# A change to a kernel

A Trainium2 kernel in Tile. Each change is traced through the code before it is run; then its result is given, and at the end why.

## The inputs

From the reference program:

~~~python
D_MODEL = 1024
BATCH = 1
SEQ = 256
DEPTH = 1
EPS = 1e-6
NEG_INF = -1e30
FORCE_SCORE = 1e9
ROPE_THETA = 500000.0
Q_BLOCK = 128
A_HEADS = 8
A_KV_HEADS = 2
A_HEAD_DIM = 64
A_ROPE_DIM = A_HEAD_DIM // 4
CMP_LEN = 32
CMP_STRIDE = 16
CMP_HIDDEN = 256
SLC_LEN = 64
SLC_TOPK = 16
WINDOW = 512
A_WIDTH = A_HEADS * A_HEAD_DIM
A_KV_WIDTH = A_KV_HEADS * A_HEAD_DIM
B_HEADS = 8
Q_LORA = 256
KV_LORA = 128
B_NOPE = 64
B_ROPE = 32
B_V = 64
B_QK = B_NOPE + B_ROPE
B_WIDTH = B_HEADS * B_V
MIX_WIDTH = A_WIDTH + B_WIDTH
IN_SIZES = (A_WIDTH, A_KV_WIDTH, A_KV_WIDTH, A_KV_WIDTH, A_KV_WIDTH, A_KV_WIDTH, A_KV_WIDTH,
            3 * A_HEADS, Q_LORA, KV_LORA, B_ROPE)
IN_WIDTH = sum(IN_SIZES)
P_HEADS = 8
N_KEYS = 128
N_EXPERTS = N_KEYS * N_KEYS
P_KEY_DIM = 256
P_TOPK = 16
P_CHUNK = 128
kernel_name = 'hybrid_nsa_mla_peer_layer'
~~~

The reference program's inputs, by name, type and shape:

~~~text
x: float32 [1, 256, 1024]
positions: int32 [1, 256]
norm1_gain: float32 [1, 1024]
w_in: float32 [1, 1024, 1720]
nsa_q_gain: float32 [1, 64]
nsa_kc_gain: float32 [1, 64]
nsa_ks_gain: float32 [1, 64]
nsa_kw_gain: float32 [1, 64]
cmp_pos: float32 [1, 32, 64]
cmp_k_w1: float32 [1, 2048, 256]
cmp_k_w2: float32 [1, 256, 64]
cmp_v_w1: float32 [1, 2048, 256]
cmp_v_w2: float32 [1, 256, 64]
mla_q_lora_gain: float32 [1, 256]
mla_w_uq: float32 [1, 256, 768]
mla_kv_lora_gain: float32 [1, 128]
mla_w_ukv: float32 [1, 128, 1024]
mla_q_gain: float32 [1, 96]
mla_k_gain: float32 [1, 96]
out_gain_a: float32 [1, 512]
out_gain_b: float32 [1, 512]
w_out: float32 [1, 1024, 1024]
norm2_gain: float32 [1, 1024]
peer_w_q: float32 [1, 1024, 2048]
peer_sub_keys: float32 [1, 8, 2, 128, 128]
peer_u: float32 [1, 16384, 1024]
peer_v: float32 [1, 16384, 1024]
~~~

## The kernel

This version passes the check below. Parts that the changes do not touch are left out, as marked.

~~~python
import numpy as np
import concourse.bacc as _bacc
import concourse.bass as bass
import concourse.tile as tile
from concourse import mybir
from concourse.bass_utils import run_bass_kernel_spmd
F32 = mybir.dt.float32
F32R = mybir.dt.float32r
F16 = mybir.dt.float16
BF16 = mybir.dt.bfloat16
I32 = mybir.dt.int32
U32 = mybir.dt.uint32
AF = mybir.ActivationFunctionType
ALU = mybir.AluOpType
AX = mybir.AxisListType
PSUM = bass.MemoryType.PSUM
EPS = 1e-6
NEG = -1e30
LOWEST = -3e38
ROPE_THETA = 500000.0
GSCALE = 32768.0
MAGIC = 12582912.0
TWO_PI = 6.283185307179586
PI_DOWN = 3.1415925025939941
C_ID = 0
C_SEL = 128
C_BLK = 256
C_CMN = 264
C_CM1 = 296
C_INV = 328
C_IOTA = 344
C_TRI = 472
C_I16 = 600
C_ONE = 616
C_N = 617
P_G1 = 0
P_G2 = 8
P_OG = 16
P_QL = 24
P_KVL = 26
P_POS = 27
P_N = 43
R_Q = 0
R_KS = 64
R_KW = 128
R_KC = 192
R_BQ = 256
R_BK = 352
R_N = 448
WIN_GROUPS = (256, 184, 256, 256, 256, 256, 256)
def _constants():
    c = np.zeros((128, C_N), np.float32)
    p = np.arange(128)
# ... lines 54 to 60 left out
    for tt in range(2):
        t = tt * 128 + p
        for n in range(16):
            ok = (16 * n + 31 <= t) if n < 15 else np.zeros(128, bool)
            c[:, C_CMN + tt * 16 + n] = np.where(ok, 0.0, NEG if n < 15 else LOWEST)
            c[:, C_CM1 + tt * 16 + n] = ok
    c[:, C_INV:C_INV + 16] = (ROPE_THETA ** (-np.arange(0, 32, 2) / 32)).astype(np.float32)
# ... lines 68 to 72 left out
def body(tc, nc, ap, dbg=None):
    V, A, T, G, S = nc.vector, nc.scalar, nc.tensor, nc.gpsimd, nc.sync
    def tap(name, src):
        if dbg and name in dbg:
            S.dma_start(out=ap["dbg_" + name], in_=src)
    from contextlib import ExitStack
    with ExitStack() as ctx:
        pool = lambda name, bufs, **k: ctx.enter_context(tc.tile_pool(name=name, bufs=bufs, **k))
# ... lines 81 to 86 left out
        big = tc.alloc_tile_pool(name="big", bufs=1)
        def slot(i, name, dt=F32):
            return big.tile([128, 4096], dt, tag="b%d" % i, name=name)
        class Ring:
            def __init__(self, ap, size, n):
                self.ap, self.size, self.n, self.i = ap, size, n, 0
            def __call__(self, w=None):
                o = (self.i % self.n) * self.size
                self.i += 1
                return self.ap[:, o:o + (w or self.size)]
        def bank(name):
            return ps.tile([128, 512], F32, tag="ps", name=name)
        def raw(name):
            return rawp.tile([128, 1024], F32, tag="raw", name=name)
        def small(shape, name, dt=F32, bufs=None):
            return sm.tile(shape, dt, tag=name, name=name, bufs=bufs or 2)
        def mm3(out, ahi, alo, bhi, blo, start, stop):
            T.matmul(out, lhsT=ahi, rhs=bhi, start=start, stop=False)
            T.matmul(out, lhsT=ahi, rhs=blo, start=False, stop=False)
            T.matmul(out, lhsT=alo, rhs=bhi, start=False, stop=stop)
        def rsqrt(out, ss, n, p=128, m=1):
            x = small([128, 16], "rs_x")[:p, :m]
            y = small([128, 16], "rs_y")[:p, :m]
            t = small([128, 16], "rs_t")[:p, :m]
            V.tensor_scalar(x, ss, 1.0 / n, EPS, op0=ALU.mult, op1=ALU.add)
            V.tensor_scalar(y.bitcast(U32), x.bitcast(U32), 1, None, op0=ALU.logical_shift_right)
            V.tensor_scalar(y.bitcast(I32), y.bitcast(I32), -1.0, float(0x5F3759DF), op0=ALU.mult, op1=ALU.add)
            V.tensor_scalar(x, x, -0.5, None, op0=ALU.mult)
            for i in range(3):
                o = out if i == 2 else y
                V.tensor_tensor(t, y, y, op=ALU.mult)
                V.tensor_tensor(t, t, x, op=ALU.mult)
                V.scalar_tensor_tensor(o, t, 1.5, y, op0=ALU.add, op1=ALU.mult)
        fe = slot(0, "fe")
        r_tsf = Ring(fe[:, 0:1024], 512, 2)
# ... lines 122 to 129 left out
        for tt in range(2):
            S.dma_start(out=x[:, tt, :], in_=ap["x"][tt * 128:(tt + 1) * 128, :])
        con = cst.tile([128, C_N], F32, name="con")
        A.dma_start(out=con, in_=ap["con"])
        pp = cst.tile([128, P_N], F32, name="pp")
        A.dma_start(out=pp, in_=ap["pp"])
        ident = con[:, C_ID:C_ID + 128]
        one = con[:, C_ONE:C_ONE + 1]
        posi = cst.tile([128, 3], I32, name="posi")
        G.memset(posi, 0)
        for tt in range(2):
# ... lines 141 to 143 left out
        offs = np.cumsum([0] + [8 * g for g in WIN_GROUPS])
        def split_pack(src, i, w, name):
            d = slot(i, name + "s", F32R)
            hi, lo = d[:, :8 * w], d[:, 2048:2048 + 8 * w]
            for q in range(2):
                r = raw(name)[:, :4 * w]
                cs = slice(q * 4 * w, (q + 1) * 4 * w)
                S.dma_start(out=r, in_=src[:, cs])
                A.activation(out=hi[:, cs], in_=r, func=AF.Copy)
                V.tensor_tensor(lo[:, cs], r, hi[:, cs].bitcast(F32), op=ALU.subtract)
            return (hi.rearrange("p (k n) -> p k n", k=8), lo.rearrange("p (k n) -> p k n", k=8))
        def win_pack(gi, i):
            return split_pack(ap["win"][:, offs[gi]:offs[gi + 1]], i, WIN_GROUPS[gi], "win%d" % gi)
        def transposed_split(src, gain_col, dst):
            for tt in range(2):
                for kk in range(2):
# ... lines 160 to 164 left out
                    V.tensor_tensor(f, b.rearrange("p (k n) -> p k n", k=4),
                                    pp[:, gain_col + kk * 4:gain_col + kk * 4 + 4, None].broadcast_to((128, 4, 128)), op=ALU.mult)
                    h = dst[:, kk * 4:kk * 4 + 4, 0, tt * 128:(tt + 1) * 128]
                    A.activation(out=h, in_=f, func=AF.Copy)
                    V.tensor_tensor(dst[:, kk * 4:kk * 4 + 4, 1, tt * 128:(tt + 1) * 128], f, h.bitcast(F32), op=ALU.subtract)
        def norm_rows(src, name):
            ss = small([128, 2], name + "_ss")
            rs = small([128, 2], name + "_rs")
            xs = xs1.rearrange("p (t d) -> p t d", t=2)
            for tt in range(2):
                A.activation(out=xs[:, tt, :], in_=src[:, tt, :], func=AF.Square, accum_out=ss[:, tt:tt + 1])
            rsqrt(rs, ss, 1024.0, 128, 2)
            for tt in range(2):
                V.tensor_scalar(xs[:, tt, :], src[:, tt, :], rs[:, tt:tt + 1], None, op0=ALU.mult)
            return xs
        xnT = cst.tile([128, 8, 2, 256], F32R, name="xnT", tag="xT")
# ... lines 181 to 184 left out
        posf = cst.tile([128, 3], F32, name="posf")
# ... lines 186 to 189 left out
        V.tensor_scalar(kf, ang, 1.0 / TWO_PI, None, op0=ALU.mult)
        V.tensor_scalar(kf, kf, MAGIC, None, op0=ALU.add)
        V.tensor_scalar(kf, kf, MAGIC, None, op0=ALU.subtract)
        c1 = 6.28125
        c2 = float(np.float32(round((TWO_PI - c1) * 2 ** 20) / 2 ** 20))
        c3 = float(np.float32(TWO_PI - c1 - c2))
        for c in (c1, c2, c3):
            V.scalar_tensor_tensor(ang, kf, -c, ang, op0=ALU.mult, op1=ALU.add)
        V.tensor_scalar(ang, ang, PI_DOWN, -PI_DOWN, op0=ALU.min, op1=ALU.max)
        A.activation(out=sinf, in_=ang, func=AF.Sin)
        V.scalar_tensor_tensor(kf, ang, -1.0, ang, op0=ALU.mult, op1=ALU.max)
        V.tensor_scalar(kf, kf, -1.0, TWO_PI / 4, op0=ALU.mult, op1=ALU.add)
        A.activation(out=cosf, in_=kf, func=AF.Sin)
        V.tensor_scalar(ang, sinf, -1.0, None, op0=ALU.mult)
        nsin = ang
        def rotate(X, H, half, col, step, p=128, dst=None):
            cv = cosf[:p, col * 16:(col + 1) * 16:step][:, None, None, :].broadcast_to((p, H, 2, half))
            sv = sinf[:p, col * 16:(col + 1) * 16:step][:, None, :].broadcast_to((p, H, half))
            nv = nsin[:p, col * 16:(col + 1) * 16:step][:, None, :].broadcast_to((p, H, half))
            t1 = r_rt1(H * 2 * half)[:p].rearrange("p (h a f) -> p h a f", h=H, a=2)
            t2 = r_rt2(H * 2 * half)[:p].rearrange("p (h a f) -> p h a f", h=H, a=2)
            Xv = X.rearrange("p h (a f) -> p h a f", a=2)
            D = Xv if dst is None else dst.rearrange("p h (a f) -> p h a f", a=2)
            V.tensor_tensor(t1, Xv, cv, op=ALU.mult)
            V.tensor_tensor(t2[:, :, 0, :], Xv[:, :, 1, :], nv, op=ALU.mult)
            V.tensor_tensor(t2[:, :, 1, :], Xv[:, :, 0, :], sv, op=ALU.mult)
            V.tensor_tensor(D, t1, t2, op=ALU.add)
        wsm = slot(5, "wsm")
        wuq = wsm[:, 0:1536].rearrange("p (k n) -> p k n", k=2)
# ... lines 219 to 224 left out
        A.dma_start(out=wsm[:, 0:2560], in_=ap["wu"])
        rows = ap["rows"].tensor
        A.dma_start(out=gA[:, 0:8, :], in_=bass.AP(tensor=rows, offset=R_Q, ap=[[0, 128], [0, 8], [1, 64]]))
        A.dma_start(out=gA[:, 8:10, :], in_=bass.AP(tensor=rows, offset=R_KS, ap=[[0, 128], [0, 2], [1, 64]]))
        A.dma_start(out=gA[:, 10:12, :], in_=bass.AP(tensor=rows, offset=R_KW, ap=[[0, 128], [0, 2], [1, 64]]))
        A.dma_start(out=gB, in_=bass.AP(tensor=rows, offset=R_KC, ap=[[0, 128], [1, 256]]))
        A.dma_start(out=w2, in_=ap["w2"])
# ... lines 232 to 245 left out
        for tt in range(2):
# ... lines 247 to 263 left out
            rotate(krg[:, None, :], 1, 16, tt, 1, dst=rkr[:, tt, None, :])
            A.activation(out=gate[:, tt, :], in_=b[:, 416:440], func=AF.Exp, scale=-1.0)
            V.tensor_scalar(gate[:, tt, :], gate[:, tt, :], 1.0, None, op0=ALU.add)
            V.reciprocal(gate[:, tt, :], gate[:, tt, :])
            bt = bank("lowT")
# ... lines 269 to 287 left out
        for v in range(2):
            for ch in range(2):
                for g in range(2):
                    V.tensor_tensor(blk[:, v, ch * 8:ch * 8 + 8, g, 0:15],
                                    kv6[:, v, g, ch:ch + 15, :, 0].rearrange("p n c -> p c n"),
                                    pp[:, P_POS + ch * 8:P_POS + ch * 8 + 8, None].broadcast_to((128, 8, 15)), op=ALU.add)
        qkB = slot(4, "qkB")
        qTb = qkB[:, 0:2048].rearrange("p (h t) -> p h t", h=8)
# ... lines 296 to 299 left out
        vB = ring.tile([128, 1024], F32, tag="hi", name="vB").rearrange("p (t n) -> p t n", t=2)
# ... lines 301 to 304 left out
        for tt in range(2):
            tsl = slice(tt * 128, (tt + 1) * 128)
            ssq = small([128, 16], "b_ss")
            rb = small([128, 16], "b_rs")
# ... lines 309 to 317 left out
            for i in range(2):
                A.activation(out=sqb[:, i * 384:(i + 1) * 384], in_=bq[i][:, :384], func=AF.Square)
            V.tensor_reduce(out=ssq[:, 0:8], in_=sqb.rearrange("p (h d) -> p h d", h=8), axis=AX.X, op=ALU.add)
            sqk = r_sq()
            A.activation(out=sqk, in_=bk, func=AF.Square)
            V.tensor_reduce(out=ssq[:, 8:16], in_=sqk.rearrange("p (h d) -> p h d", h=8), axis=AX.X, op=ALU.add)
            V.tensor_scalar(ssq[:, 8:16], ssq[:, 8:16], krss[:, tt:tt + 1], None, op0=ALU.add)
            rsqrt(rb, ssq, 96.0, 128, 16)
            for i in range(2):
                V.tensor_tensor(qn[:, i * 4:(i + 1) * 4, :], bq[i][:, :384].rearrange("p (h d) -> p h d", h=4),
                                rb[:, i * 4:(i + 1) * 4, None].broadcast_to((128, 4, 96)), op=ALU.mult)
            V.tensor_tensor(kn[:, :, 0:64], bk.rearrange("p (h d) -> p h d", h=8), rb[:, 8:16, None].broadcast_to((128, 8, 64)), op=ALU.mult)
            V.tensor_tensor(kn[:, :, 64:96], rkr[:, tt, None, :].broadcast_to((128, 8, 32)), rb[:, 8:16, None].broadcast_to((128, 8, 32)), op=ALU.mult)
            G.tensor_tensor(qn, qn, gBQ[:, None, :].broadcast_to((128, 8, 96)), op=ALU.mult)
            G.tensor_tensor(kn[:, :, 0:64], kn[:, :, 0:64], gBK[:, None, 0:64].broadcast_to((128, 8, 64)), op=ALU.mult)
            rotate(qn[:, :, 64:96], 8, 16, tt, 1)
            for src, dst in ((kn, kTb), (qn, qTb)):
# ... lines 335 to 340 left out
        for nm_, gi, i, c0 in (("aq", 3, 3, 0), ("aq", 4, 2, 256), ("ak", 5, 3, 0), ("ak", 6, 2, 256)):
            hi, lo = win_pack(gi, i)
            for tt in range(2):
                tsl = slice(tt * 128, (tt + 1) * 128)
                if c0 == 0:
                    aps[nm_, tt] = bank(nm_)
# ... lines 347 to 349 left out
        for tt in range(2):
            tsl = slice(tt * 128, (tt + 1) * 128)
            bq, bk = aps["aq", tt], aps["ak", tt]
            ssq = small([128, 12], "a_ss")
# ... lines 354 to 356 left out
            A.activation(out=vA[:, tt, :], in_=bk[:, 256:512], func=AF.Copy)
            V.tensor_reduce(out=ssq, in_=sqb.rearrange("p (h d) -> p h d", h=12), axis=AX.X, op=ALU.add)
            rsqrt(rb, ssq, 64.0, 128, 12)
            V.tensor_tensor(qa[:, 0:8, :], bq.rearrange("p (h d) -> p h d", h=8), rb[:, 0:8, None].broadcast_to((128, 8, 64)), op=ALU.mult)
            V.tensor_tensor(qa[:, 8:12, :], bk[:, 0:256].rearrange("p (h d) -> p h d", h=4), rb[:, 8:12, None].broadcast_to((128, 4, 64)), op=ALU.mult)
            V.tensor_tensor(qa, qa, gA, op=ALU.mult)
            rotate(qa[:, :, 0:16], 12, 8, tt, 2)
# ... lines 364 to 383 left out
        A.activation(out=hg, in_=bh[:, :256].rearrange("p (v f n) -> p v f n", v=2, f=2), func=AF.Gelu_apprx_tanh)
# ... lines 385 to 390 left out
        Z = cm[:64, 3456:3584]
# ... lines 392 to 396 left out
        A.activation(out=kc, in_=b2[:64, 0:64], func=AF.Square, accum_out=ssc)
        rsqrt(rsc, ssc, 64.0, 64, 1)
        A.activation(out=vc, in_=b2[:64, 64:128], func=AF.Copy)
# ... lines 400 to 406 left out
        T.matmul(b3[:, 64:128], lhsT=con[:64, C_SEL:C_SEL + 128], rhs=vc, start=True, stop=True)
        V.tensor_tensor(VCb, b3[:, 64:128][:, None, :].broadcast_to((128, 8, 64)),
                        con[:, C_BLK:C_BLK + 8, None].broadcast_to((128, 8, 64)), op=ALU.mult)
        mixs = slot(7, "mix", F32R)
        mixT = mixs.rearrange("p (c s t) -> p c s t", c=8, s=2)
        ro = cst.tile([128, 2, 2], F32, name="ro")
        ev = [0]
        def evac(dst, src):
            ev[0] ^= 1
            if ev[0]:
                A.activation(out=dst, in_=src, func=AF.Copy)
            else:
                V.tensor_copy(dst, src)
        def finish(o, tt, ab):
            tsl = slice(tt * 128, (tt + 1) * 128)
            ov = o.rearrange("p (c t) -> p c t", c=4)
            s2 = r_sq().rearrange("p (c t) -> p c t", c=4)
            A.activation(out=s2, in_=ov, func=AF.Square)
            f = r_tsf().rearrange("p (c t) -> p c t", c=4)
            V.tensor_tensor(f, ov, pp[:, P_OG + ab * 4:P_OG + ab * 4 + 4, None].broadcast_to((128, 4, 128)), op=ALU.mult)
            h = mixT[:, ab * 4:ab * 4 + 4, 0, tsl]
            A.activation(out=h, in_=f, func=AF.Copy)
            V.tensor_tensor(mixT[:, ab * 4:ab * 4 + 4, 1, tsl], f, h.bitcast(F32), op=ALU.subtract)
            b = bank("o_ss")
            for c in range(4):
# ... lines 432 to 434 left out
        PT = slot(3, "PT")
        for tt in (1, 0):
            nk = 128 * (tt + 1)
            hb = 512 // nk
            nkc = tt + 1
            tsl = slice(tt * 128, (tt + 1) * 128)
            oB = acc.tile([128, 512], F32, tag="acc", name="oB")
            for hp in range(8 // hb):
# ... lines 443 to 445 left out
                for hh in range(hb):
                    T.matmul(bs[:, hh, :], lhsT=qTb[:96, h0 + hh, tsl], rhs=kTb[:96, h0 + hh, :nk], start=(hh == 0), stop=False)
                T.matmul(bs[:, :, nk - 128:nk], lhsT=idb, rhs=trim[:, None, :].broadcast_to((128, hb, 128)), start=False, stop=True)
                nm = small([128, 4], "nmB")
                su = small([128, 4], "suB")
                V.tensor_reduce(out=nm[:, :hb], in_=bs, axis=AX.X, op=ALU.max, negate=True)
                P = Pt[:, (hp % 4) * 512:(hp % 4 + 1) * 512].rearrange("p (h n) -> p h n", h=hb)
                for hh in range(hb):
                    A.activation(out=P[:, hh, :], in_=bs[:, hh, :], func=AF.Exp, bias=nm[:, hh:hh + 1], accum_out=su[:, hh:hh + 1])
                V.reciprocal(su[:, :hb], su[:, :hb])
                for hh in range(hb):
# ... lines 457 to 465 left out
                for hh in range(hb):
                    h = h0 + hh
                    for c in range(nkc):
                        T.matmul(oB[(h % 2) * 64:(h % 2) * 64 + 64, (h // 2) * 128:(h // 2 + 1) * 128],
                                 lhsT=vB[:, c, h * 64:(h + 1) * 64], rhs=ptv[:, hh, c, :],
                                 start=(h < 2 and c == 0), stop=(h >= 6 and c == nkc - 1))
            finish(oB, tt, 1)
        for tt in (1, 0):
            nk = 128 * (tt + 1)
            nkc = tt + 1
            tsl = slice(tt * 128, (tt + 1) * 128)
            oA = acc.tile([128, 512], F32, tag="acc", name="oA")
            b = bank("sC")
# ... lines 479 to 483 left out
            V.tensor_tensor(pc, b[:, 0:256].rearrange("p (m n) -> p m n", m=8)[:, :, 0:16],
                            con[:, C_CMN + tt * 16:C_CMN + tt * 16 + 16][:, None, :].broadcast_to((128, 8, 16)), op=ALU.add)
            V.tensor_reduce(out=m8, in_=pc, axis=AX.X, op=ALU.max)
            V.tensor_tensor(pc, pc, m8[:, :, None].broadcast_to((128, 8, 16)), op=ALU.subtract)
            A.activation(out=pc, in_=pc, func=AF.Exp)
            V.tensor_reduce(out=m8, in_=pc, axis=AX.X, op=ALU.add)
            V.reciprocal(m8, m8)
            V.tensor_tensor(m8, m8, gate[:, tt, 0:8], op=ALU.mult)
            V.tensor_tensor(pc, pc, m8[:, :, None].broadcast_to((128, 8, 16)), op=ALU.mult)
            V.tensor_tensor(pc, pc, con[:, C_CM1 + tt * 16:C_CM1 + tt * 16 + 16][:, None, :].broadcast_to((128, 8, 16)), op=ALU.mult)
            bt = bank("pTC")
            T.transpose(bt[:, 0:128], pc, ident)
# ... lines 496 to 499 left out
            for g in range(2):
                gs = slice(g * 64, (g + 1) * 64)
                su = small([128, 4, 2], "suA")
                Pg = Pt[:, g * 2048:g * 2048 + 8 * nk].rearrange("p (r b n) -> p r b n", r=4, b=2)
                for r in range(4):
                    b = bank("sA")
                    bs = b[:, :2 * nk].rearrange("p (b n) -> p b n", b=2)
                    T.matmul(bs, lhsT=qTa[gs, r, tsl], rhs=kTa[gs, :, :nk], start=True, stop=False)
                    T.matmul(bs[:, :, nk - 128:nk], lhsT=idb, rhs=trim[:, None, :].broadcast_to((128, 2, 128)), start=False, stop=True)
                    nm = small([128, 2], "nmA")
                    V.tensor_reduce(out=nm, in_=bs, axis=AX.X, op=ALU.max, negate=True)
                    for br in range(2):
                        A.activation(out=Pg[:, r, br, :], in_=bs[:, br, :], func=AF.Exp, bias=nm[:, br:br + 1], accum_out=su[:, r, br:br + 1])
                V.reciprocal(su, su)
                gv = gate[:, tt, :].rearrange("p (b r g) -> p r b g", b=3, r=4)
# ... lines 515 to 526 left out
                        T.matmul(oA[gs, :], lhsT=vA[:, c, br * 128 + g * 64:br * 128 + (g + 1) * 64], rhs=pt, start=False, stop=(n == 2 * nkc - 1))
                        n += 1
            finish(oA, tt, 0)
        wos = [split_pack(ap["wout"][:, n * 2048:(n + 1) * 2048], i, 256, "wo") for n, i in enumerate((5, 4, 6, 2))]
        for n in range(4):
            wo_hi, wo_lo = wos[n]
            b = bank("wo")
            b1 = bank("wo1")
            for tt in range(2):
                tsl = slice(tt * 128, (tt + 1) * 128)
                for ab, bb in ((1, b), (0, b1)):
                    o = bb[:, tt * 256:(tt + 1) * 256]
                    for c in range(4):
                        cc = ab * 4 + c
                        mm3(o, mixT[:, cc, 0, tsl], mixT[:, cc, 1, tsl], wo_hi[:, cc, :], wo_lo[:, cc, :], c == 0, c == 3)
                    xv = x[:, tt, n * 256:(n + 1) * 256]
                    V.scalar_tensor_tensor(xv, o, ro[:, tt, ab:ab + 1], xv, op0=ALU.mult, op1=ALU.add)
        h = x
        tap("h", h)
        hs = nc.dram_tensor("hs", (256, 1024), F32, kind="Internal").ap()
        for tt in range(2):
            S.dma_start(out=hs[tt * 128:(tt + 1) * 128, :], in_=h[:, tt, :])
        xtT = cst.tile([128, 8, 2, 256], F32R, name="xtT", tag="xT")
        xs = norm_rows(h, "n2")
        transposed_split(xs, P_G2, xtT)
        tap("xtT", xtT.bitcast(F32))
        big.release()
        bpool = pool("bp", 1, reuse_waits="tile")
        B = bpool.tile([128, 128, 256], F32, name="B")
        Bf = B.rearrange("p j t -> p (j t)")
        qT = Bf[:, 64 * 256:80 * 256].rearrange("p (m t) -> p m t", m=16)
        keys = Bf[:, 80 * 256:88 * 256]
        sqq = Bf[:, 88 * 256:92 * 256]
        tk = Bf[:, 96 * 256:112 * 256]
        sc = Bf[:, 112 * 256:128 * 256].rearrange("p (t m n) -> p t m n", t=2, m=16)
        cand = tk[:, 0:2048].rearrange("p (h a b) -> p h a b", h=8, a=16)
        candf = tk[:, 0:2048].rearrange("p (h n) -> p h n", h=8)
        top = tk[:, 2048:2304].rearrange("p (m k) -> p m k", m=16)
        ixf = tk[:, 2304:2560].rearrange("p (m k) -> p m k", m=16)
        vals = tk[:, 2560:2688].rearrange("p (h k) -> p h k", h=8)
        res = tk[:, 2688:3072].rearrange("p (a m) -> p a m", a=3)
        abf = tk[:, 3072:3328].rearrange("p (a m) -> p a m", a=2)
        ixu = tk[:, 3328:3584].bitcast(U32).rearrange("p (m k) -> p m k", m=16)
        ciu = tk[:, 3584:3712].bitcast(U32).rearrange("p (h k) -> p h k", h=8)
        abu = tk[:, 3712:3968].bitcast(U32).rearrange("p (a m) -> p a m", a=2)
        eq = sqq
        rq = cst.tile([128, 16], F32, name="rq")
        idx = cst.tile([128, 2, 256], F16, name="idx")
        gf = cst.tile([128, 2, 256], F16, name="gf")
        iot = cst.tile([128, 128, 4], F16, name="iot")
        V.tensor_copy(iot, con[:, C_IOTA:C_IOTA + 128, None].broadcast_to((128, 128, 4)))
        S.dma_start(out=keys, in_=ap["keys"])
        state = {"done": 0, "routed": 0}
        NQ, NU = 16, 128
        N = NQ + 2 * NU
        raws, parts, pend = {}, {}, {}
        def load(s):
            if s >= N:
                return
            r = raw("raw")
            if s < NQ:
                src = ap["wq"][:, s * 1024:(s + 1) * 1024]
            elif s < NQ + NU:
                src = ap["u"][s - NQ]
            else:
                src = ap["v"][:, (s - NQ - NU) * 1024:(s - NQ - NU + 1) * 1024]
            S.dma_start(out=r, in_=src)
            raws[s] = r
        def split(s):
            if s >= N:
                return
            src = raws.pop(s)
            hi = ring.tile([128, 1024], F32R, tag="hi", name="hi")
            lo = ring.tile([128, 1024], F32R, tag="lo", name="lo")
            A.activation(out=hi, in_=src, func=AF.Copy)
            e = G if (s < NQ + NU and s % 2) else V
            e.tensor_tensor(lo, src, hi.bitcast(F32), op=ALU.subtract)
            parts[s] = (hi, lo)
            if s >= NQ + NU + 2:
                wsplit(s - NQ - NU)
        wparts = {}
        def wsplit(j):
            w = ring.tile([128, 2, 256], F32R, tag="w", name="w", bufs=2)
            A.activation(out=w[:, 0, :], in_=B[:, j, :], func=AF.Copy)
            V.tensor_tensor(w[:, 1, :], B[:, j, :], w[:, 0, :].bitcast(F32), op=ALU.subtract)
            wparts[j] = w
        def xproj(out, s):
            hi, lo = parts.pop(s)
            hv = hi.rearrange("p (k m) -> p k m", k=8)
            lv = lo.rearrange("p (k m) -> p k m", k=8)
            for k in range(8):
                for q in range(2):
                    T.matmul(out, lhsT=hv[:, k, :], rhs=xtT[:, k, q, :], start=(k == 0 and q == 0), stop=False)
            for k in range(8):
                T.matmul(out, lhsT=lv[:, k, :], rhs=xtT[:, k, 0, :], start=False, stop=(k == 7))
        def topk_steps(tt):
            for m in range(16):
                v8 = top[:, m, :]
                s = sc[:, tt, m, :]
                V.max(out=v8[:, 0:8], in_=s)
                V.max_index(out=ixu[:, m, 0:8], in_max=v8[:, 0:8], in_values=s)
                V.match_replace(out=s, in_to_replace=v8[:, 0:8], in_values=s, imm_value=LOWEST)
                V.max(out=v8[:, 8:16], in_=s)
                V.max_index(out=ixu[:, m, 8:16], in_max=v8[:, 8:16], in_values=s)
                yield
            V.tensor_copy(ixf, ixu)
            tv = top.rearrange("p (h two) k -> p h two k", two=2)
            V.tensor_tensor(cand, tv[:, :, 0, :, None].broadcast_to((128, 8, 16, 16)), tv[:, :, 1, None, :].broadcast_to((128, 8, 16, 16)), op=ALU.add)
            yield
            for h in range(8):
                v8 = vals[:, h, :]
                s = candf[:, h, :]
                V.max(out=v8[:, 0:8], in_=s)
                V.max_index(out=ciu[:, h, 0:8], in_max=v8[:, 0:8], in_values=s)
                V.match_replace(out=s, in_to_replace=v8[:, 0:8], in_values=s, imm_value=LOWEST)
                V.max(out=v8[:, 8:16], in_=s)
                V.max_index(out=ciu[:, h, 8:16], in_max=v8[:, 8:16], in_values=s)
                yield
            cf = ciu.rearrange("p h k -> p (h k)")
            V.tensor_scalar(abu[:, 0, :], cf, 4, None, op0=ALU.logical_shift_right)
            V.tensor_scalar(abu[:, 1, :], cf, 15, None, op0=ALU.bitwise_and)
            V.tensor_copy(abf, abu)
            iv = ixf.rearrange("p (h two) k -> p h two k", two=2)
            i16 = con[:, C_I16:C_I16 + 16]
            for w in range(2):
                for q in range(2):
                    e4 = eq.rearrange("p (h k a) -> p h k a", h=4, k=16)
                    e3 = eq.rearrange("p (m a) -> p m a", m=64)
                    V.tensor_tensor(e3, i16[:, None, :].broadcast_to((128, 64, 16)),
                                    abf[:, w, q * 64:(q + 1) * 64, None].broadcast_to((128, 64, 16)), op=ALU.is_equal)
                    V.tensor_tensor(e4, e4, iv[:, q * 4:(q + 1) * 4, w, None, :].broadcast_to((128, 4, 16, 16)), op=ALU.mult)
                    V.tensor_reduce(out=res[:, w, q * 64:(q + 1) * 64], in_=e3, axis=AX.X, op=ALU.add)
                    yield
            g = res[:, 2, :].rearrange("p (h k) -> p h k", h=8)
            V.tensor_tensor(g, vals, vals[:, :, 0:1].broadcast_to((128, 8, 16)), op=ALU.subtract)
            V.tensor_tensor(g, g, rq[:, tt * 8:(tt + 1) * 8, None].broadcast_to((128, 8, 16)), op=ALU.mult)
            A.activation(out=g, in_=g, func=AF.Exp)
            s8 = small([128, 8], "s8")
            V.tensor_reduce(out=s8, in_=g, axis=AX.X, op=ALU.add)
            V.reciprocal(s8, s8)
            V.tensor_scalar(s8, s8, GSCALE, None, op0=ALU.mult)
            V.tensor_tensor(g, g, s8[:, :, None].broadcast_to((128, 8, 16)), op=ALU.mult)
            yield
            bt = bank("rT")
            for i in range(3):
                T.transpose(bt[:, i * 128:(i + 1) * 128], res[:, i, :], ident)
            tsl = slice(tt * 128, (tt + 1) * 128)
            V.tensor_copy(idx[:, :, tsl], bt[:, 0:256].rearrange("p (a t) -> p a t", a=2))
            V.tensor_copy(gf[:, 0, tsl], bt[:, 256:384])
            V.tensor_tensor(gf[:, 1, tsl], bt[:, 256:384], gf[:, 0, tsl], op=ALU.subtract)
            yield
        def onehots(t4):
            tsl = slice(t4 * 4, t4 * 4 + 4)
            o2 = small([128, 128, 4], "o2", F16, bufs=1)
            o = small([128, 3, 128, 4], "oh", F16)
            bc = lambda a: a[:, None, tsl].broadcast_to((128, 128, 4))
            V.tensor_tensor(o[:, 0], iot, bc(idx[:, 0, :]), op=ALU.is_equal)
            V.tensor_tensor(o2, iot, bc(idx[:, 1, :]), op=ALU.is_equal)
            for q in range(2):
                V.tensor_tensor(o[:, 1 + q], o2, bc(gf[:, q, :]), op=ALU.mult)
            return o
        def route_mm(o):
            b = acc.tile([128, 512], F32, tag="acc", name="g").rearrange("p (i j) -> p i j", i=4)
            for i in range(4):
                for q in range(2):
                    T.matmul(b[:, i, :], lhsT=o[:, 0, :, i], rhs=o[:, 1 + q, :, i], start=(q == 0), stop=(q == 1))
            return b
        def route_out(b, t4):
            n = state["done"]
            bv = b.rearrange("p i j -> p j i")
            tsl = slice(t4 * 4, t4 * 4 + 4)
            V.tensor_tensor(B[:, :n, tsl], bv[:, :n, :], B[:, :n, tsl], op=ALU.mult)
            if n < 128:
                A.activation(out=B[:, n:, tsl], in_=bv[:, n:, :], func=AF.Copy)
            state["routed"] = t4 * 4 + 4
        def work_steps():
            for tt in range(2):
                yield from topk_steps(tt)
            q1 = q2 = None
            for t4 in range(66):
                if q2 is not None:
                    route_out(q2, t4 - 2)
                q2 = route_mm(q1) if q1 is not None else None
                q1 = onehots(t4) if t4 < 64 else None
                yield
                yield
        work = work_steps()
        with tc.manual_schedule():
            for s in range(4):
                load(s)
            split(0)
            split(1)
            bss = acc.tile([128, 512], F32, tag="acc", name="qss")
            b = None
            for s in range(NQ):
                load(s + 4)
                split(s + 2)
                if s % 2 == 0:
                    b = bank("q")
                m2 = s // 2
                xproj(b[:, (s % 2) * 256:(s % 2) * 256 + 256], s)
                if s % 2 == 0:
                    if s:
                        pend["scores"]()
                    continue
                A.activation(out=qT[:, 2 * m2:2 * m2 + 2, :], in_=b.rearrange("p (m t) -> p m t", m=2), func=AF.Copy)
                sqv = sqq[:, (m2 % 2) * 512:(m2 % 2 + 1) * 512]
                A.activation(out=sqv, in_=b, func=AF.Square)
                def scores(m2=m2, sqv=sqv):
                    for tt in range(2):
                        for i in range(2):
                            T.matmul(bss[:, tt * 8 + m2:tt * 8 + m2 + 1], lhsT=sqv[:, i * 256 + tt * 128:i * 256 + (tt + 1) * 128],
                                     rhs=one, start=(i == 0), stop=(i == 1))
                    bs = bank("s")
                    for tt in range(2):
                        for i in range(2):
                            m = 2 * m2 + i
                            T.matmul(bs[:, (tt * 2 + i) * 128:(tt * 2 + i + 1) * 128], lhsT=qT[:, m, tt * 128:(tt + 1) * 128],
                                     rhs=keys[:, m * 128:(m + 1) * 128], start=True, stop=True)
                    A.activation(out=sc[:, :, 2 * m2:2 * m2 + 2, :], in_=bs.rearrange("p (t m n) -> p t m n", t=2, m=2), func=AF.Copy)
                pend["scores"] = scores
                if s > 2:
                    for _ in range(2):
                        next(work, None)
            for s in range(NQ, NQ + NU):
                j = s - NQ
                load(s + 4)
                split(s + 2)
                if s % 2 == 0:
                    b = bank("a")
                xproj(b[:, (s % 2) * 256:(s % 2) * 256 + 256], s)
                if j == 0:
                    pend["scores"]()
                    rsqrt(rq, bss[:, 0:16], 256.0, 128, 16)
                if s % 2:
                    td = state["routed"]
                    dst = B[:, j - 1:j + 1, :]
                    bv = b.rearrange("p (j t) -> p j t", j=2)
                    if td < 256:
                        A.activation(out=dst[:, :, td:], in_=bv[:, :, td:], func=AF.Gelu_apprx_tanh)
                    if td > 0:
                        a = ring.tile([128, 2, 256], F32, tag="w", name="gl", bufs=2)
                        A.activation(out=a[:, :, :td], in_=bv[:, :, :td], func=AF.Gelu_apprx_tanh)
                        V.tensor_tensor(dst[:, :, :td], a[:, :, :td], dst[:, :, :td], op=ALU.mult)
                    state["done"] = j + 1
                for _ in range(2):
                    next(work, None)
            for _ in work:
                pass
            wsplit(0)
            wsplit(1)
            ya = [[bank("y") for n in range(2)] for tt in range(2)]
            for s in range(NQ + NU, N):
                j = s - NQ - NU
                load(s + 4)
                split(s + 2)
                (hi, lo), wh = parts.pop(s), wparts.pop(j)
                for tt in range(2):
                    tsl = slice(tt * 128, (tt + 1) * 128)
                    for q, src in ((0, hi), (0, lo), (1, hi)):
                        for n in range(2):
                            T.matmul(ya[tt][n], lhsT=wh[:, q, tsl], rhs=src[:, n * 512:(n + 1) * 512],
                                     start=(j == 0 and q == 0 and src is hi), stop=(j == 127 and q == 1))
        hr = [raw("hr") for tt in range(2)]
        for tt in range(2):
            S.dma_start(out=hr[tt], in_=hs[tt * 128:(tt + 1) * 128, :])
        for tt in range(2):
            for n in range(2):
                hv = hr[tt][:, n * 512:(n + 1) * 512]
                V.scalar_tensor_tensor(hv, ya[tt][n], 1.0 / GSCALE, hv, op0=ALU.mult, op1=ALU.add)
                S.dma_start(out=ap["out"][tt * 128:(tt + 1) * 128, n * 512:(n + 1) * 512], in_=hv)
IN_SIZES = (512, 128, 128, 128, 128, 128, 128, 24, 256, 128, 32)
def layout(x, positions, norm1_gain, w_in,
           nsa_q_gain, nsa_kc_gain, nsa_ks_gain, nsa_kw_gain,
           cmp_pos, cmp_k_w1, cmp_k_w2, cmp_v_w1, cmp_v_w2,
           mla_q_lora_gain, mla_w_uq, mla_kv_lora_gain, mla_w_ukv, mla_q_gain, mla_k_gain,
           out_gain_a, out_gain_b, w_out,
           norm2_gain, peer_w_q, peer_sub_keys, peer_u, peer_v):
    n = np.asarray
    off = np.cumsum((0,) + IN_SIZES)
    o = {k: int(v) for k, v in zip(("q", "kc", "vc", "ks", "vs", "kw", "vw", "gate", "cq", "ckv", "kr"), off)}
    qcols = [o["q"] + (g * 4 + r) * 64 + d for r in range(4) for g in range(2) for d in range(64)]
    gcols = [o["gate"] + (g * 4 + r) * 3 + b for b in range(3) for r in range(4) for g in range(2)]
    rng = lambda k, w: list(range(o[k], o[k] + w))
    groups = (rng("cq", 256), rng("ckv", 128) + rng("kr", 32) + gcols, rng("kc", 128) + rng("vc", 128),
              qcols[:256], qcols[256:], rng("ks", 128) + rng("kw", 128), rng("vs", 128) + rng("vw", 128))
    w = n(w_in)[0].reshape(8, 128, -1)
    win = np.concatenate([w[:, :, g].transpose(1, 0, 2).reshape(128, -1) for g in groups], axis=1)
    col = lambda v, k: n(v)[0].reshape(k, 128).T
    oga = n(out_gain_a)[0].reshape(2, 4, 64).transpose(0, 2, 1).reshape(128, 4)
    pp = np.concatenate([col(norm1_gain, 8), col(norm2_gain, 8), oga, col(out_gain_b, 4),
                         col(mla_q_lora_gain, 2), col(mla_kv_lora_gain, 1),
                         n(cmp_pos)[0].reshape(16, 128).T], axis=1)
    rows = np.concatenate([n(v)[0] for v in (nsa_q_gain, nsa_ks_gain, nsa_kw_gain, nsa_kc_gain, mla_q_gain, mla_k_gain)])[None, :]
    wukv = n(mla_w_ukv)[0].reshape(128, 8, 2, 64).transpose(0, 2, 1, 3).reshape(128, 1024)
    wu = np.concatenate([n(mla_w_uq)[0].reshape(2, 128, 768).transpose(1, 0, 2).reshape(128, 1536), wukv], axis=1)
    w1 = np.stack([n(m)[0].reshape(16, 128, 256).transpose(1, 0, 2).reshape(128, 4096) for m in (cmp_k_w1, cmp_v_w1)])
    w2 = np.stack([n(m)[0].reshape(2, 128, 64).transpose(1, 0, 2) for m in (cmp_k_w2, cmp_v_w2)], axis=1).reshape(128, 256)
    wo = n(w_out)[0]
# ... lines 826 to 835 left out
def kernel(x, positions, norm1_gain, w_in,
# ... lines 837 to 848 left out
    ap = {k: nc.dram_tensor(k, a.shape, mybir.dt.from_np(a.dtype), kind="ExternalInput").ap() for k, a in arrays.items()}
    ap["out"] = nc.dram_tensor("out", (256, 1024), F32, kind="ExternalOutput").ap()
# ... lines 851 to 855 left out
~~~

## The check

Each version is built for the chip and then run in the instruction-level simulator with its race detector on. The run must end, and the outputs must be finite and agree with the reference within bounds. A version can fail by a data race, a semaphore race, a deadlock, NaN or inf, wrong values, a read of memory that it has not written, or a refusal by the build. The simulator fills memory that was never written with NaN and refuses most reads of bytes that still belong to an earlier tile. Tile gives a tile its slot at its first write; tiles of one tag take their slots in the order in which the code first writes them, while other ready work may be reordered; a deadlock over slots is found when the kernel is built.

## Change 1, to the kernel above

~~~diff
--- before.py
+++ after.py
@@ -626,26 +626,36 @@
                 V.max(out=v8[:, 0:8], in_=s)
                 V.max_index(out=ixu[:, m, 0:8], in_max=v8[:, 0:8], in_values=s)
                 V.match_replace(out=s, in_to_replace=v8[:, 0:8], in_values=s, imm_value=LOWEST)
+                yield 0.6
                 V.max(out=v8[:, 8:16], in_=s)
                 V.max_index(out=ixu[:, m, 8:16], in_max=v8[:, 8:16], in_values=s)
-                yield
+                yield 0.4
             V.tensor_copy(ixf, ixu)
+            yield 0.3
             tv = top.rearrange("p (h two) k -> p h two k", two=2)
-            V.tensor_tensor(cand, tv[:, :, 0, :, None].broadcast_to((128, 8, 16, 16)), tv[:, :, 1, None, :].broadcast_to((128, 8, 16, 16)), op=ALU.add)
-            yield
+            for q in range(2):
+                hs_ = slice(q * 4, q * 4 + 4)
+                V.tensor_tensor(cand[:, hs_], tv[:, hs_, 0, :, None].broadcast_to((128, 4, 16, 16)), tv[:, hs_, 1, None, :].broadcast_to((128, 4, 16, 16)), op=ALU.add)
+                yield 1.1
             for h in range(8):
                 v8 = vals[:, h, :]
                 s = candf[:, h, :]
                 V.max(out=v8[:, 0:8], in_=s)
                 V.max_index(out=ciu[:, h, 0:8], in_max=v8[:, 0:8], in_values=s)
                 V.match_replace(out=s, in_to_replace=v8[:, 0:8], in_values=s, imm_value=LOWEST)
+                yield 1.0
                 V.max(out=v8[:, 8:16], in_=s)
                 V.max_index(out=ciu[:, h, 8:16], in_max=v8[:, 8:16], in_values=s)
-                yield
+                yield 0.7
+            g = res[:, 2, :].rearrange("p (h k) -> p h k", h=8)
+            V.tensor_tensor(g, vals, vals[:, :, 0:1].broadcast_to((128, 8, 16)), op=ALU.subtract)
+            V.tensor_tensor(g, g, rq[:, tt * 8:(tt + 1) * 8, None].broadcast_to((128, 8, 16)), op=ALU.mult)
+            A.activation(out=g, in_=g, func=AF.Exp)
             cf = ciu.rearrange("p h k -> p (h k)")
             V.tensor_scalar(abu[:, 0, :], cf, 4, None, op0=ALU.logical_shift_right)
             V.tensor_scalar(abu[:, 1, :], cf, 15, None, op0=ALU.bitwise_and)
             V.tensor_copy(abf, abu)
+            yield 1.0
             iv = ixf.rearrange("p (h two) k -> p h two k", two=2)
             i16 = con[:, C_I16:C_I16 + 16]
             for w in range(2):
@@ -654,27 +664,27 @@
                     e3 = eq.rearrange("p (m a) -> p m a", m=64)
                     V.tensor_tensor(e3, i16[:, None, :].broadcast_to((128, 64, 16)),
                                     abf[:, w, q * 64:(q + 1) * 64, None].broadcast_to((128, 64, 16)), op=ALU.is_equal)
+                    yield 1.1
                     V.tensor_tensor(e4, e4, iv[:, q * 4:(q + 1) * 4, w, None, :].broadcast_to((128, 4, 16, 16)), op=ALU.mult)
+                    yield 1.1
                     V.tensor_reduce(out=res[:, w, q * 64:(q + 1) * 64], in_=e3, axis=AX.X, op=ALU.add)
-                    yield
-            g = res[:, 2, :].rearrange("p (h k) -> p h k", h=8)
-            V.tensor_tensor(g, vals, vals[:, :, 0:1].broadcast_to((128, 8, 16)), op=ALU.subtract)
-            V.tensor_tensor(g, g, rq[:, tt * 8:(tt + 1) * 8, None].broadcast_to((128, 8, 16)), op=ALU.mult)
-            A.activation(out=g, in_=g, func=AF.Exp)
+                    yield 1.1
             s8 = small([128, 8], "s8")
             V.tensor_reduce(out=s8, in_=g, axis=AX.X, op=ALU.add)
             V.reciprocal(s8, s8)
             V.tensor_scalar(s8, s8, GSCALE, None, op0=ALU.mult)
             V.tensor_tensor(g, g, s8[:, :, None].broadcast_to((128, 8, 16)), op=ALU.mult)
-            yield
+            yield 0.6
+        def topk_out(tt):
             bt = bank("rT")
             for i in range(3):
                 T.transpose(bt[:, i * 128:(i + 1) * 128], res[:, i, :], ident)
             tsl = slice(tt * 128, (tt + 1) * 128)
+            yield None
             V.tensor_copy(idx[:, :, tsl], bt[:, 0:256].rearrange("p (a t) -> p a t", a=2))
             V.tensor_copy(gf[:, 0, tsl], bt[:, 256:384])
             V.tensor_tensor(gf[:, 1, tsl], bt[:, 256:384], gf[:, 0, tsl], op=ALU.subtract)
-            yield
+            yield 0.8
         def onehots(t4):
             tsl = slice(t4 * 4, t4 * 4 + 4)
             o2 = small([128, 128, 4], "o2", F16, bufs=1)
@@ -702,14 +712,25 @@
         def work_steps():
             for tt in range(2):
                 yield from topk_steps(tt)
-            q1 = q2 = None
+                for _ in range(3):
+                    yield None
+                yield from topk_out(tt)
+            yield None
+            q = [None] * 4
             for t4 in range(66):
-                if q2 is not None:
-                    route_out(q2, t4 - 2)
-                q2 = route_mm(q1) if q1 is not None else None
-                q1 = onehots(t4) if t4 < 64 else None
-                yield
-                yield
+                if q[2] is not None:
+                    route_out(q[2], t4 - 2)
+                q = [None, onehots(t4) if t4 < 64 else None, route_mm(q[1]) if q[1] is not None else None]
+                yield 1.4 + 0.35
+                yield None
+        credit = [0.0]
+        def work_for(us):
+            credit[0] = min(credit[0] + us, 4.0)
+            while credit[0] > 0:
+                c = next(work, None)
+                if c is None:
+                    break
+                credit[0] -= c
         work = work_steps()
         with tc.manual_schedule():
             for s in range(4):
@@ -746,8 +767,7 @@
                     A.activation(out=sc[:, :, 2 * m2:2 * m2 + 2, :], in_=bs.rearrange("p (t m n) -> p t m n", t=2, m=2), func=AF.Copy)
                 pend["scores"] = scores
                 if s > 2:
-                    for _ in range(2):
-                        next(work, None)
+                    work_for(3.0)
             for s in range(NQ, NQ + NU):
                 j = s - NQ
                 load(s + 4)
@@ -769,8 +789,8 @@
                         A.activation(out=a[:, :, :td], in_=bv[:, :, :td], func=AF.Gelu_apprx_tanh)
                         V.tensor_tensor(dst[:, :, :td], a[:, :, :td], dst[:, :, :td], op=ALU.mult)
                     state["done"] = j + 1
-                for _ in range(2):
-                    next(work, None)
+                td = state["routed"]
+                work_for(2.45 - (0 if s % 2 else 1.15) - (0.6 if td and s % 2 else 0))
             for _ in work:
                 pass
             wsplit(0)
~~~

### Trace

**Step 1. The diff, hunk by hunk.**
- `topk_steps`, first loop: the step for each `m` is cut in two (`yield 0.6`, `yield 0.4`). It touches `top`, `ixu` and `sc`, all views of `B`.
- `cand` is built in two halves of four heads, and the second loop is cut in two (1.0, 0.7).
- The computation of `g` (`res[:, 2, :]`, `vals`, `rq`) moves ahead of the `eq` passes, which now yield after each instruction.
- `topk_out(tt)` is split off: PSUM tag of `bank("rT")`, with a `yield None` between transposes and copies.
- `work_steps`: the list `q` replaces `q1`, `q2`. `onehots` (tags `o2`, `oh`) is now called before `route_mm` (tag `acc`).
- `work_for(us)` pulls work by cost credit. The `wq` loop calls `work_for(3.0)` at odd `s > 2`. The `u` loop calls it with 2.45 less deductions.

**Step 2. First-loop shapes.** Each half step keeps its instructions: `V.max`, `V.max_index`, `V.match_replace` on `s = sc[:, tt, m, :]`, then the second `max` and `max_index`. Shapes are unchanged, and `top[:, m, 0:8]` is written before it is read. The cut alone alters no order inside one `m`.

**Step 3. Who writes `sc`, and when?** The only writer is in `scores`: `A.activation(out=sc[:, :, 2 * m2:2 * m2 + 2, :], ...)`. The closure is stored at odd `s` by `pend["scores"] = scores` and called at the next even `s` by `if s: pend["scores"]()`.
- s=1: closure for m2=0 stored.
- s=2: it is called, so columns m=0,1 are written.
- s=3: closure for m2=1 stored, not called, then work is pulled.
- s=4: m=2,3 are written.

At odd s=2k+1, therefore, only m up to 2k-1 have been written in traced order.

**Step 4. How far did the old pace go?** Two `next(work, None)` per odd `s` from s=3 took m=0,1 at s=3, m=2,3 at s=5, and m=12,13 at s=15. That matches the writes exactly, with no slack at all. Does the new pace keep to that?

**Step 5. Credit at s=3, by hand.** `credit[0] = min(0 + 3.0, 4.0)` = 3.0.
- next 1: first half of m=0, cost 0.6, credit 2.4.
- next 2: second half of m=0, cost 0.4, credit 2.0.
- next 3 and 4: m=1, credit about 1.0.
- next 5: credit is still above 0, so the first half of m=2 is traced. Its first instruction is `V.max(out=v8[:, 0:8], in_=s)` with `s = sc[:, 0, 2, :]`.
- next 6: credit about 0.4, second half of m=2.

Rounding cannot alter next 5, which starts at about 1.0. No `None` is yielded earlier and nothing in `work_for` looks at which scores exist.

**Step 6. Can dependency tracking save it?** A read traced before its writer has nothing to wait for. The later activation at s=4 becomes a write after this read, so the tracked order is the wrong one: read first. The issue also sits inside `tc.manual_schedule()`. No line delays the read.

**Step 7. What bytes are there?** `sc` is `Bf[:, 112 * 256:128 * 256]`, with columns 28672 to 32767 of `B`. For tt=0, m=2 the read covers 28928 to 29055. Prior writes to `B` are `keys` (20480 to 22527), `qT` (from 16384, at most the columns of m=0..3 by s=3), `sqq` (22528 to 23551), `tk` fields (24576 upward, below 28672), and the `sc` columns of m=0,1: 28672 to 28927 for tt=0 and 30720 to 30975 for tt=1. None covers 28928 to 29055. `B` follows `big.release()` with `reuse_waits="tile"`, so those bytes are either left from a released slot or untouched. Either way `B` never wrote them before the read.

**Step 8. Does it recur?** At s=5 the credit is about 3 again, taking m=3,4,5 while m=0..3 are written. At s=7, m=6,7,8 are taken while m=0..5 are written. The gap repeats, so the s=3 event is no isolated accident. `match_replace` also puts its output into unwritten columns, which `scores` later overwrites; that would spoil the results too, but it comes after the first read.

**Step 9. The moved `g`.** It needs `rq`, written by `rsqrt(rq, bss...)` at j=0. Seven calls give 21.0. Reaching `g` costs 16 + 0.3 + 2.2 + 13.6 = 32.1, so `g` is traced in the `u` loop. At j=0 `rsqrt` precedes `work_for`. `vals` is complete by then, and `res[:, 2]` is separate from `res[:, 0:2]`. This closes.

**Step 10. `eq` over `sqq`.** `scores` reads `sqv` until j=0, while `eq` writes start beyond cost 33.1. The ranges in time do not cross, and tracked dependencies order the rest.

**Step 11. Is the scratch in `B` finished before the GELU output reaches it?** The top-k work costs about 46.9 per `tt`, plus 0.8 for `topk_out`: some 95 in all. After 21, 74 remain. An early pair of `u` steps gives 1.30 + 2.45 = 3.75, so about 40 steps are needed, plus the few `None` stops. `sqq` begins at j=88. The scratch is free in time.

**Step 12. `topk_out`.** `res` is written again only by `topk_steps(1)`, which begins after `topk_out(0)` has traced its transposes. The `rT` bank stays live over one `None` stop. The copies out of it are VectorE reads of PSUM, legal, and the next work call traces them.

**Step 13. The `q` list.** t4=0: `onehots(0)`. t4=1: `onehots(1)`, then `route_mm` of set 0. t4=2: `route_out(q[2], 0)`, then `onehots(2)` and `route_mm` of set 1. t4=64 multiplies set 63, t4=65 outputs index 63. With two `oh` slots, `onehots(2)` takes the slot of set 0, whose matmuls were traced at t4=1. The indices agree with the old form. The final `for _ in work: pass` ignores `None` values and drains everything.

**Step 14. Weighing.** The routing rewrite and the moved `g` hold. The pacing does not: at s=3 three `m` steps are pulled with scores for only two. This read of unwritten `sc` columns is fixed by Python trace order, so it occurs on every schedule and precedes any effect on values. The forecast is a refused read of bytes that `B` has not written; NaN or wrong top-k values would only be later symptoms.

Verdict before the run: it reads memory that it has not written, or goes out of bounds (chance of passing: 3 in 100).

### Result

The version read memory that it had not written, or went out of bounds.

~~~text
RuntimeError: Attempt to read data for sbuf tensor B_1861 (id: 157) accessed memory that's potentially conflicting with
  - wos_1557 (line 89, 
~~~

## Trying a fix

Steps 5 and 7 found it. B_1861 (id 157) is the tensor being read; wos_1557, with line 89, is the earlier tile, and the message is cut there. Credit cannot tell which score columns exist, so each `m` must wait until `scores` has written its columns.

~~~diff
--- before.py
+++ after.py
@@ -577,5 +577,5 @@
         V.tensor_copy(iot, con[:, C_IOTA:C_IOTA + 128, None].broadcast_to((128, 128, 4)))
         S.dma_start(out=keys, in_=ap["keys"])
-        state = {"done": 0, "routed": 0}
+        state = {"done": 0, "routed": 0, "scored": 0}
         NQ, NU = 16, 128
         N = NQ + 2 * NU
@@ -622,4 +622,6 @@
         def topk_steps(tt):
             for m in range(16):
+                while m >= state["scored"]:
+                    yield None
                 v8 = top[:, m, :]
                 s = sc[:, tt, m, :]
@@ -766,4 +768,5 @@
                                      rhs=keys[:, m * 128:(m + 1) * 128], start=True, stop=True)
                     A.activation(out=sc[:, :, 2 * m2:2 * m2 + 2, :], in_=bs.rearrange("p (t m n) -> p t m n", t=2, m=2), func=AF.Copy)
+                    state["scored"] = 2 * m2 + 2
                 pend["scores"] = scores
                 if s > 2:
~~~

At s=3 `scored` is 2, so m=2 yields `None` and `work_for` stops. m=14 waits for j=0, when `scored` reaches 16 and `rq` exists, so the wait ends before the drain. About 81.4 of 95.4 cost units then remain, some 45 to 50 `u` steps, short of `sqq` at j=88. The carried credit is capped at 4.0. The residual risk is a second fault, perhaps around the `rT` bank held over a stop. Chance of passing: 88 in 100.

The patched version passed the check.

The patched version passed in the simulator (it was not run on a chip), with the moved `g`, the `q` list and `topk_out` kept. The patch cures the fault: `scored` rises only after the activation that produces the scores has been traced. In the `wq` loop it gives up pulling a third `m`, so the pace there is again two per odd `s`. The `rT` risk did not show; the forecast's count of `u` steps was not measured.

## Why change 1 failed

The tracked dependencies order a read after a write only if the write is traced first; the printed code fixes that order, and the checker's refusal agrees with it. Before the change, the fixed two `next(work, None)` per odd `s` kept the reads behind `scores`. A chip would be harmed too (not run): `V.max` would take stale bytes of an earlier tile as scores, and by the code the routing would be wrong.

The trace in hindsight. The forecast before the run was right, by the true cause. Step 5 decided it, with the writer dates of step 3. Step 3 is worded too widely: `V.match_replace(out=s, ...)` also writes `sc`, as step 8 says, but the activation in `scores` is the only producer of the scores, so the conclusion stands. Step 8 is wrong that the overwritten output of `match_replace` would spoil the results too: each `m` pulled early has both its halves traced before `scores` writes its columns, so the harm lies in the stale reads. Step 7 left open whether the bytes were "left from a released slot or untouched"; the message settles the former. Step 12 rests partly on left-out lines, since the buffer count behind `bank` is not printed. The patched version keeps the moved `g`, the `q` list and `topk_out`, and its pass agrees with steps 9, 12 and 13 in the simulator.

To carry over. When a change replaces a fixed count of generator steps by a cost budget, count how many steps have been pulled by the end of each budget call, carried credit included, and check that the producers of all that they read have been traced by then. A read traced ahead of its producer gets no wait on it.
